# A change to a kernel

A Trainium2 kernel in raw Bass. Each change is traced through the code before it is run; then its result is given, and at the end why.

## The inputs

From the reference program:

~~~python
D_MODEL = 1024
BATCH = 1
SEQ = 128
DEPTH = 2
DEC_BATCH = 1
DEC_SEQ = 512
PAST_LEN = 128
GRID_W = 64
HEAD_DIM = 64
H_A = 4
H_B = 8
H_C = 8
KV_C = 2
NA_KH = 8
NA_KW = 16
ROPE_THETA = 10000.0
N_EXPERTS = 16
N_GROUPS = 4
EXPERTS_PER_GROUP = N_EXPERTS // N_GROUPS
TOP_K = 2
D_EXPERT = 256
Q_BLOCK = 128
N_BRANCH = 3
BRANCH_W = H_B * HEAD_DIM
LN_EPS = 1e-5
RMS_EPS = 1e-6
IN_SPLITS = (2 * H_A * HEAD_DIM, 2 * H_A * HEAD_DIM, H_A * 2 * HEAD_DIM,
             H_B * HEAD_DIM, H_B * HEAD_DIM, H_B * HEAD_DIM,
             H_C * HEAD_DIM, KV_C * HEAD_DIM, KV_C * HEAD_DIM)
V_PIECES = (2, 5, 8)
kernel_name = 'hybrid_diffusion_parallel_mixer_step'
~~~

The reference program's inputs, by name, type and shape:

~~~text
x_prompt: float32 [1, 128, 1024]
x_sample: float32 [1, 512, 1024]
c: float32 [1, 1024]
cache_a_k: float32 [1, 2, 128, 2, 4, 64]
cache_a_v: float32 [1, 2, 128, 4, 128]
cache_b_k: float32 [1, 2, 128, 8, 64]
cache_b_v: float32 [1, 2, 128, 8, 64]
cache_c_k: float32 [1, 2, 128, 2, 64]
cache_c_v: float32 [1, 2, 128, 2, 64]
c_ctx: float32 [1024]
w_mod: float32 [2, 1024, 6144]
b_mod: float32 [2, 6144]
w_in: float32 [2, 1024, 3840]
w_gate: float32 [2, 1024, 3072]
b_gate: float32 [2, 3072]
lam: float32 [2, 4, 64]
a_subln: float32 [2, 128]
rpb: float32 [2, 8, 15, 31]
c_qnorm: float32 [2, 64]
c_knorm: float32 [2, 64]
w_br: float32 [2, 3, 512, 1024]
w_o: float32 [2, 1024, 1024]
ln_g: float32 [2, 2, 1024]
ln_b: float32 [2, 2, 1024]
w_router: float32 [1024, 16]
router_bias: float32 [16]
moe_w1: float32 [2, 16, 1024, 256]
moe_w3: float32 [2, 16, 1024, 256]
moe_w2: float32 [2, 16, 256, 1024]
~~~

## The kernel

This version passes the check below. Parts that the changes do not touch are left out, as marked.

~~~python
import math
import numpy as np
import concourse.bass as bass
from concourse import mybir
from contextlib import ExitStack
D = 1024
KB = D // 128
DEPTH = 2
LAT = 4
NT = LAT + 1
CTX = LAT
TOK = NT * 128
# ... lines 13 to 130 left out
def build_kernel(nc, A, OUT):
# ... lines 132 to 141 left out
    with ctx:
# ... lines 143 to 204 left out
        lnst = area(26112, 16 * NT).rearrange("p (t a) -> p t a", t=NT)
# ... lines 206 to 209 left out
        h2 = area(13824, 2048).rearrange("p (s n) -> p s n", s=2)
        SH = area(15872, 2048).rearrange("p (v n) -> p v n", v=2)
        SC = area(24064, 2048).rearrange("p (v n) -> p v n", v=2)
# ... lines 213 to 244 left out
        def raw_logits(t):
            return ps[:, 5, 128:128 + NE] if t == CTX else ps[:, 4, NE * t:NE * t + NE]
# ... lines 247 to 289 left out
        h_out = [sem("expert_inputs_stored_0"), sem("expert_inputs_stored_1")]
# ... lines 291 to 297 left out
        v_h2, v_rt, v_hot, v_idx, v_nmr = sem("h2_ready"), sem("chosen_ready"), sem("slot_onehot_ready"), sem("slot_tokens_ready"), sem("mean_ready")
# ... lines 299 to 313 left out
        g_rs, g_mb, g_zero = sem("rstd_ready"), sem("bias_masked"), sem("kT_zeroed")
# ... lines 315 to 320 left out
            def step(self, ins, s, wait=True):
                ins.then_inc(s, 1)
                self.n[s.num] = self.n.get(s.num, 0) + 1
                if wait:
                    self.eng.wait_ge(s, self.n[s.num])
# ... lines 326 to 330 left out
        def kept_bank(layer, i):
            return 5 if layer == 0 and i == CTX else bank_of(i)
# ... lines 333 to 342 left out
        NEW_K = [i for i, (br, c, t) in enumerate(PU) if t == CTX and CHUNK_TYPE[c] in ("k", "kv") and not turned(c)]
# ... lines 344 to 390 left out
        def further_ranks(ch, j):
# ... lines 392 to 397 left out
            ch.step(nc.vector.tensor_scalar(rk, rk, ovf[:, 1, col], None, ALU.subtract), v_chain)
        def half_stats(ch, t, n):
            ch.step(nc.vector.bn_stats(lnst[:, t, 6 * n:6 * n + 6], x[:, t, 512 * n:512 * n + 512]), v_chain)
        def whole_stats(ch, t):
            ch.step(nc.vector.bn_aggr(lnst[:, t, 12:14], lnst[:, t, 0:12]), v_chain)
            ch.step(nc.vector.tensor_scalar(small[:, 32 + t:33 + t], lnst[:, t, 13:14], LN_EPS, None, ALU.add), v_lnv)
        def scale_power(pool, ch, t):
            pool.wait_ge(v_lnv, t + 1)
            ch.step(nc.gpsimd.tensor_tensor(lnst[:, t, 15:16], small[:, 32 + t:33 + t], half[:, 0:1], ALU.pow), g_rs)
# ... lines 407 to 477 left out
        for layer in range(DEPTH):
# ... lines 479 to 481 left out
            with nc.Block(no_gpsimd_drain=True) as block:
# ... lines 483 to 518 left out
                def _(pool):
# ... lines 520 to 543 left out
                    for br in range(3):
                        ns, vw = (4, 512) if br < 2 else (2, 128)
                        if br:
                            pool.wait_ge(pe_pv, ITEMS * br)
                        elif layer:
                            for t in range(NT):
                                pool.wait_ge(a_n, t + 1)
                            pool.dma_start(A["x_state"].rearrange("t p n -> p t n"), x[:]).then_inc(x_out, 16)
                        pool.dma_start(KT[:, 0:ns, 640:768], A["cache_kT"][layer, br][:, 0:ns, :]).then_inc(cache_k_in, 16)
                        pool.dma_start(V[:, 5, 0:vw], A["cache_v"][layer, br][:, 0:vw]).then_inc(cache_v_in, 16)
                        if br == 1:
                            if layer == 0:
                                pool.wait_ge(consts_in, 16 * len(names))
                            load_bias(0)
                            for lo in MB_ZERO:
                                ch.step(nc.gpsimd.memset(MB[:, :, lo:lo + 128], 0.0), g_zero)
                            if layer == 0:
                                zero_row = y_all[ZERO_ROW:ZERO_ROW + 1, :].rearrange("r (p n) -> (r p) n", p=8)
                                pool.dma_start(zero_row, MB[0:8, 0, MB_ZERO[0]:MB_ZERO[0] + 128]).then_inc(zero_out, 16)
                            for g in range(LAT):
                                masked_bias(0, g)
                            load_bias(1)
                        for c in CHUNKS[br]:
                            if c in (6, 7):
                                for t in range(NT):
                                    pool.wait_ge(v_sq, 5 + 5 * (c - 6) + t + 1)
                                    nh = 8 if c == 6 else 2
                                    powers(small[:, 8:8 + nh], small[:, 0:nh])
                            i = PU.index((br, c, CTX))
                            typ = CHUNK_TYPE[c]
                            if typ == "k" and turned(c):
                                pool.wait_ge(a_copy, AU.index(PU.index((br, c, units(c) - 1))) + 1)
                                pool.dma_start(OUT["bk"][layer].rearrange("p (b t) -> p b t", b=4), KT[:, :, LTOK:TOK]).then_inc(new_k_out, 16)
                                pool.wait_ge(new_k_out, 16 * (br + 1))
                            elif typ in ("k", "kv"):
                                q = QU.index(i)
                                if i in DU:
                                    pool.wait_ge(v_unit, DU.index(i) + 1)
                                else:
                                    pool.wait_ge(a_copy, AU.index(i) + 1)
                                if typ == "k":
                                    pool.dma_start(OUT["ak"][layer], tok[:, q % 2, 0:512]).then_inc(new_k_out, 16)
                                else:
                                    pool.dma_start(OUT["ck"][layer].rearrange("t (h d) -> t h d", h=2),
                                                   tok[:, q % 2, 0:256].rearrange("p (h a d) -> p h a d", h=2, a=2)[:, :, 0, :]).then_inc(new_k_out, 16)
                                pool.wait_ge(new_k_out, 16 * (br + 1))
                            if typ in ("v", "kv"):
                                pool.wait_ge(a_copy, AU.index(i) + 1)
                                pool.dma_start(OUT[("av", "bv", "cv")[br]][layer], V[:, CTX, 0:vw]).then_inc(new_v_out, 16)
                                pool.wait_ge(new_v_out, 16 * (br + 1))
                        if br == 0:
                            for u in range(5):
                                pool.wait_ge(v_sq, u + 1)
                                powers(small[:, 8:12], small[:, 0:4])
                        if br == 1:
                            for b in range(1, 4):
                                for g in range(LAT):
                                    masked_bias(b, g)
                                if b < 3:
                                    load_bias(b + 1)
                    pool.wait_ge(pe_pv, 3 * ITEMS)
                    pool.dma_start(rows[:], A["rows"][layer]).then_inc(rows_in, 16)
                    pool.wait_ge(mrow_out, 16 * 2 * STRIPS)
                    def spread(dst, q, s):
                        for v in range(2):
                            pool.dma_start(dst[:, v, :], A["mrows"][v, q].partition_broadcast(128)).then_inc(s, 16)
                    spread(G1, 0, g1_in)
                    if not last_layer:
                        pool.wait_ge(pe_mod, 5)
                    spread(SH, 1, g_in)
                    spread(SC, 2, g_in)
                    if not last_layer:
                        pool.wait_ge(v_z, 3 * KB)
                        pool.dma_start(par[:], A["par"][layer + 1]).then_inc(next_par_in, 16)
# ... lines 618 to 623 stand in the diff
                    pool.wait_ge(h_out[0], 16 * ((NT + 1) // 2))
                    pool.wait_ge(h_out[1], 16 * (NT // 2))
                    def gather_weights(e):
                        if e >= 3:
                            pool.wait_ge(v_y, e - 2)
                        pool.indirect_dma_start(out=slot_w[:, e, :], out_offset=None, in_=A["comb"],
                                                in_offset=bass.IndirectOffsetOnAxis(ap=idx[:, e:e + 1], axis=0)).then_inc(wg_in[e % 3], 16)
                    for e in range(NB):
                        pool.wait_ge(v_idx, e + 1)
                        if e >= 3:
# ... lines 634 to 640 stand in the diff
                            gather_weights(n)
                    for n in range(3):
                        pool.wait_ge(wg_in[n], 16 * len(range(n, NB, 3)))
                    for s in (cache_k_in, cache_v_in):
                        pool.wait_ge(s, 48)
                    pool.wait_ge(bias_in, 16 * 4)
                    pool.wait_ge(rows_in, 16)
                    if layer == 0:
                        pool.wait_ge(count_in, 16)
                        pool.wait_ge(consts_in, 16 * len(names))
                    pool.wait_ge(g_in, 16 * 4)
                    pool.wait_ge(g1_in, 16 * 2)
                    if layer:
                        pool.wait_ge(x_out, 16)
                    if not last_layer:
                        pool.wait_ge(next_par_in, 16)
                    pool.wait_ge(g2_in, 32)
                    for s in range(3):
                        pool.wait_ge(xg_in[s], 16 * len(range(s, NB, 3)))
                    if layer == 0:
                        pool.wait_ge(zero_out, 16)
                    pool.dma_reset(all_sems)
                    if last_layer:
                        for n in range(2):
                            pool.wait_ge(y_out[n], 16 * stores(layer, NE, n))
                        pool.wait_ge(v_x, NT)
                        pool.wait_ge(v_yrow, 2)
                        for t in range(EARLY):
                            fetch_last(pool, t)
                        pool.wait_ge(v_ov, 1)
                @block.tensor
                def _(pe):
                    piece, owed, waited = [0], [0], set()
                    by_pe = [i for i in range(n_pieces) if not summed_by_dve(layer, i)]
                    def take(kind, j=0):
                        i = by_pe[piece[0] + j]
                        assert pieces[i][1][0] == kind, (pieces[i], kind)
                        if i not in waited and i >= (PRELOADED if layer else 0):
                            waited.add(i)
                            pe.wait_ge(full[slot_of(layer, i)], 16 * loads_by(layer, i))
                        return ring[:, slot_of(layer, i), :]
                    def used(n):
                        owed[0] += n
                        piece[0] += n
                    def mm(out, w, m, start, stop, frees=True, **kw):
                        ins = nc.tensor.matmul(out, w, m, start=start, stop=stop, **kw)
                        if frees and owed[0]:
                            owed[0] -= 1
                            ins.then_inc(freed, 1)
                        return ins
                    n_mod = [0]
                    def mod_piece(n, ahead):
                        if n == 0 and n_mod[0]:
                            pe.wait_ge(a_mod, n_mod[0])
                        w = take("mod", ahead)
                        for j in range(STRIPS):
                            ins = mm if j < STRIPS - 1 else nc.tensor.matmul
                            last = ins(ps[32 * j:32 * j + 32, 6, :], cs[:, 2 * n + j // 2, :], w[:, 512 * j:512 * j + 512],
                                       start=n == 0, stop=n == KB // 2 - 1)
                        if n == KB // 2 - 1:
                            last.then_inc(pe_mod, 1)
                            n_mod[0] += 1
                    def sum_partials(g, acc):
                        pe.wait_ge(v_freed, KB * g)
                        if n_mod[0]:
                            pe.wait_ge(a_mod, n_mod[0])
                        for v in range(2):
                            for j in range(STRIPS):
                                last = nc.tensor.matmul(ps[32 * j:32 * j + 32, 6, :], unit_col[:, v, :], acc[v][:, 512 * j:512 * j + 512],
                                                        start=v == 0, stop=v == 1)
                        last.then_inc(pe_mod, 1)
# ... lines 712 to 727 left out
                    if layer == 0:
# ... lines 729 to 740 left out
                        transpose_x(CTX, 0)
                        pe.wait_ge(a_raw, NT)
                    def transpose_unit(q):
# ... lines 744 to 748 left out
                        if layer == 0 and q == 1:
                            pe.wait_ge(a_copy, AU.index(CTX) + 1)
# ... lines 751 to 756 left out
                    def first_units(h):
                        for t in range(NT):
                            if t == CTX:
# ... lines 760 to 775 left out
                    def project(br):
                        for n, c in enumerate(CHUNKS[br]):
                            if layer == 0 and br == 0 and n == 0:
                                for h in range(2):
                                    first_units(h)
                                continue
                            if layer and br == 0 and n == 0:
                                transpose_x(0, 4)
                            for t in range(units(c)):
# ... lines 785 to 793 left out
                                for k in range(KB):
# ... lines 795 to 804 left out
                                    if turned(c):
# ... lines 806 to 808 left out
                                        continue
# ... lines 810 to 847 left out
                    def scores(br, i):
                        if i == 0:
# ... lines 850 to 852 left out
                            for b in range(4):
                                for a in range(2):
                                    last = score_tile(br, b, a, CTX, ps[:, 2 * a, 128 * b:128 * b + 128], 512, 128)
# ... lines 856 to 901 left out
                    def mix_values(br, i):
# ... lines 903 to 907 left out
                        if i == 0:
                            for b in range(4):
                                if br == 0:
                                    last = nc.tensor.matmul(ps[:, 5, 128 * b:128 * b + 128], PT[:, 0, 128 * b:128 * b + 128],
                                                            V[:, CTX, 128 * b:128 * b + 128], start=True, stop=True)
                                else:
                                    for a in range(2):
                                        vh = 2 * b + a if br == 1 else b // 2
                                        last = nc.tensor.matmul(ps[64 * a:64 * a + 64, 5, 128 * b:128 * b + 128], V[:, CTX, 64 * vh:64 * vh + 64],
# ... lines 917 to 1005 left out
                    def router_strips(t):
                        for r in range(2):
                            pe.wait_ge(a_h2T, t + 1 + (t == CTX and r == 1))
                            if r == 0 and t:
                                pe.wait_ge(a_strip, t)
                            for j in range(STRIPS):
                                k = STRIPS * r + j
                                last = mm(ps[32 * j:32 * j + 32, 5, 0:128], wr_gain[:, int(t == CTX), k, :], hT[:, k, 128 * t:128 * t + 128],
# ... lines 1014 to 1128 left out
                def _(act):
# ... lines 1130 to 1148 left out
                    def modulate(t, first=0):
                        v = int(t == CTX)
# ... lines 1151 to 1158 left out
                    def norm_tile(t):
                        act.wait_ge(v_nmr, t + 1)
                        ch.step(nc.scalar.activation(x[:, t, :], x[:, t, :], ACT.Identity, scale=lnst[:, t, 15:16], bias=lnst[:, t, 14:15]), a_n)
                    if layer == 0:
# ... lines 1163 to 1168 left out
                        for t in range(NT):
                            if t == CTX:
# ... lines 1171 to 1173 left out
                        for h in range(2):
# ... lines 1175 to 1177 left out
                            modulate(CTX, KB // 2 * h)
# ... lines 1179 to 1198 left out
                    def project(br):
                        if br == 2:
                            act.wait_ge(new_k_out, 32)
                        for c in CHUNKS[br]:
                            for t in range(units(c)):
# ... lines 1204 to 1207 left out
                                if i in AU:
# ... lines 1209 to 1225 left out
                                    elif CHUNK_TYPE[c] in ("v", "kv"):
                                        if t == CTX and br:
# ... lines 1228 to 1251 left out
                            filled = upto
                            keep_unit(q)
                    def gates(br, hs):
                        for h in hs:
                            m, part = divmod(h, 2)
                            if br == 0 and h == 0:
                                act.wait_ge(v_lam, 3)
                            if br == 2 and h == 0:
                                act.wait_ge(v_z, 2 * KB)
                            if layer and br == 1 and h == 0:
                                act.wait_ge(x_out, 16)
                            act.wait_ge(pe_gate, 16 * br + h + 1)
                            ch.step(nc.scalar.activation(sg[br][:, m, 320 * part:320 * part + 320], ps[:, 6 + part, 0:320], ACT.Tanh,
                                                         scale=0.5, bias=bgate[:, 8 * br + m:8 * br + m + 1]), a_sg)
                    def exps(br, i):
                        act.wait_ge(v_max, max_done(br, i))
                        if i == 0:
                            ch.step(nc.scalar.activation(P[:, 0, :, 0:512], P[:, 0, :, 0:512], ACT.Exp), a_exp)
                            return
                        if i >= 2:
                            act.wait_ge(pe_pt, probs_ready(br, i - 2, chunks(br, i - 2) - 1))
                        n = 2 * (i % 8)
                        w = width(br, lat(i)[1])
                        for a in range(2):
                            dst = P[:, i % 2, a, 0:w]
                            src = dst if br == 1 else pair_score[:, a, :]
                            ins = nc.scalar.activation(dst, src, ACT.Exp, bias=nmax[:, n + a:n + a + 1], accum_out=rsum[:, n + a:n + a + 1])
                        ch.step(ins, a_exp)
                    def keep_probs(br, i, cs_):
                        for c in cs_:
                            act.wait_ge(pe_pt, probs_ready(br, i, c))
                            if c == 0 and i:
                                act.wait_ge(pe_pv, item(br, i))
                            if i and br == 0:
                                dst, src = PT[:, 0, :], flat(3, 640)
                            else:
                                w = 512 if i == 0 or br == 2 else width(br, lat(i)[1])
                                dst, src = PT[:, c, 0:w], ps[:, 3 + c, 0:w]
                            ch.step(nc.scalar.copy(dst, src), a_pt)
                    def keep_out(u):
                        act.wait_ge(pe_at, u + 1)
                        src = ps[:, 3, :]
                        dst = oT[:, :, 512:640] if u == 0 else oT[:, u - 1, 0:512]
                        ch.step(nc.scalar.copy(dst, src.rearrange("p (b t) -> p b t", b=4) if u == 0 else src), a_oT)
                    def attend(br):
                        for s in range(SLOT_COUNT):
                            if s:
                                gates(br, halves(br, s, 0))
                            if s:
                                keep_probs(br, s - 1, range(min(chunks(br, s - 1), 2)))
                            if s < ITEMS:
                                exps(br, s)
                            gates(br, [h for at in range(3) for h in halves(br, s, at) if s == 0 or at])
                            if br == 0 and s >= 3 and unit_done(s - 3) is not None:
                                keep_out(unit_done(s - 3))
                        if br == 0:
                            keep_out(4)
                    for br in range(3):
                        project(br)
                        if br == 2:
                            act.wait_ge(mrow_out, 16 * 2 * STRIPS)
                            for v in range(2):
                                with nc.allow_non_contiguous_dma(reason="columns of two rows"):
                                    act.dma_start(cols2[:, v], A["mrows"][v, 1:3].rearrange("q (k p) -> p q k", p=128)).then_inc(cols_in, 16)
                        attend(br)
                        if layer == 0 and br == 0:
                            for lo in range(NE + 1, NE + EXTRA, 4):
                                n = min(4, NE + EXTRA - lo)
                                act.dma_start(A["y_rows"][lo:lo + n], A["x"][0:n]).then_inc(y_init, 16)
                    def keep_strips(t):
                        act.wait_ge(pe_strip, t + 1)
                        if t >= 2:
# ... lines 1324 to 1330 stand in the diff
                    act.wait_ge(v_z, 3 * KB)
                    for t in range(NT):
                        act.dma_start(x[:, t, :], (A["x_state"] if layer else A["x"])[t]).then_inc(xt_in[t], 16)
                    for t in range(NT - 1):
                        store_h2(t)
                        act.wait_ge(pe_hT, 2 * t + 2)
                        ch.step(nc.scalar.copy(hT[:, :, 128 * t:128 * t + 128], flat(6, 1024).rearrange("p (k t) -> p k t", k=KB)), a_h2T)
                        if t:
                            keep_strips(t - 1)
                    keep_strips(NT - 2)
                    for n in range(2):
                        act.wait_ge(pe_hT, 2 * NT - 1 + n)
                        ch.step(nc.scalar.copy(hT[:, 4 * n:4 * n + 4, 128 * CTX:128 * CTX + 128], ps[:, 6 + n, :].rearrange("p (k t) -> p k t", k=4)), a_h2T)
                    keep_strips(NT - 1)
                    act.wait_ge(v_logit, 4)
                    ch.step(nc.scalar.activation(route[:, 0], logit, ACT.Tanh, scale=0.5), a_rt)
                    store_h2(NT - 1)
                    def keep_tokens(e):
                        act.wait_ge(pe_xg, e + 1)
                        if e >= 2:
                            act.wait_ge(pe_h, e - 1)
                        ch.step(nc.scalar.copy(xgT[:, e % 2].rearrange("p k t -> p (k t)"), flat(2, 1024)), a_xg)
                    def store_output(e):
                        act.wait_ge(v_y, e + 1)
                        act.dma_start(A["y_rows"][e], ysb[:, e % 2, :]).then_inc(y_out[e % 2], 16)
                    keep_tokens(0)
                    act.wait_ge(v_w, 1)
                    act.dma_start(A["comb"].rearrange("(t p) e -> p t e", p=128), route[:, 7]).then_inc(w_out, 16)
                    gates_ready = 2 + 10 + 2 + (2 if layer else 0)
                    for e in range(NB):
                        if e + 1 < NB:
                            keep_tokens(e + 1)
                        if e:
                            store_output(e - 1)
                        act.wait_ge(pe_h, e + 1)
                        if e:
                            act.wait_ge(v_he, e)
                        ch.step(nc.scalar.activation(sig.rearrange("p m t -> p (m t)"), ps[:, e % 2, 0:256], ACT.Tanh, scale=0.5), a_esg)
                        slot_gate(act, ch, e, gates_ready)
                    if not last_layer:
                        store_output(NB - 1)
                    else:
                        act.wait_ge(v_ov, 1)
                @block.vector
                def _(dve):
                    ch = Chain(dve)
                    V_ = nc.vector
                    def lambdas():
                        lv = lam.rearrange("p (a b n) -> p a b n", a=2, b=2)
                        lp = tmpA[:, 0:128].rearrange("p (a n) -> p a n", a=2)
                        ch.step(V_.tensor_tensor(lp, lv[:, :, 0], lv[:, :, 1], ALU.mult), v_lam)
                        ch.step(V_.reduce_sum(small[:, 0:2], lp, axis=AX.X), v_lam)
                        dve.wait_ge(a_lam, 1)
                        ch.step(V_.tensor_tensor(nlam[:], small[:, 3:4], small[:, 2:3], ALU.subtract), v_chain)
                        ch.step(V_.tensor_tensor(nlam[:], nlam[:], laminit[:, 0:1], ALU.subtract), v_chain)
                        ch.step(V_.tensor_scalar(subln, subln, laminit[:, 1:2], None, ALU.mult), v_chain)
                        ch.step(V_.tensor_scalar(bgate, bgate, 0.5, None, ALU.mult), v_lam)
                    def negated_mean(t):
                        dve.wait_ge(g_rs, t + 1)
                        ch.step(V_.tensor_scalar(lnst[:, t, 14:15], lnst[:, t, 12:13], lnst[:, t, 15:16], -1.0, ALU.mult, ALU.mult), v_nmr)
                    def modulate_half(t):
                        v = int(t == CTX)
                        dve.wait_ge(pe_xT, 2 * t + 2)
                        for k in range(KB // 2, KB):
                            ch.step(V_.tensor_scalar(hT[:, k, 128 * t:128 * t + 128], ps[:, 5, 128 * (k % 4):128 * (k % 4) + 128],
                                                     modcol[:, KB + k, v:v + 1], modcol[:, k, v:v + 1], ALU.mult, ALU.add), v_hT)
                    def scale_router(v):
                        shift, scale = cols2[:, :, 0, :], cols2[:, :, 1, :]
                        if v == 0:
                            dve.wait_ge(cols_in, 32)
                            both = lambda a: a.unsqueeze(1).to_broadcast([128, 2, KB])
                            ch.step(V_.tensor_tensor(shift, shift, both(bmod[:, 3 * KB:4 * KB]), ALU.add), v_wr)
# ... lines 1403 to 1471 left out
                    def unit(i):
# ... lines 1473 to 1497 left out
                        if t == CTX:
# ... lines 1499 to 1547 left out
                    def maxima(br, i):
                        dve.wait_ge(pe_score, item(br, i) + 1)
                        if i == 0:
# ... lines 1551 to 1555 left out
                            for a in range(2):
                                ins = V_.tensor_tensor(p4[:, a], s4[:, a], m2[:, a, :].unsqueeze(2).to_broadcast([128, 4, 128]), ALU.subtract)
# ... lines 1558 to 1642 left out
                            if br == 2 and 2 <= s <= ITEMS:
                                keep_third(s - 1)
                            if s < ITEMS:
                                finish(br, s)
                            if done is not None and br == 0:
                                norm_output(done)
                            if br == 2 and not last_layer and 1 <= s < ITEMS:
                                next_partials(s)
                    for br in range(3):
                        project(br)
                        attend(br)
                        for m in range(KB):
                            if br == 2 and m in (3, 4):
                                scale_router(m - 3)
                            dve.wait_ge(a_sg, 16 * br + 2 * m + 2)
                            dve.wait_ge(pe_br, KB * br + m + 1)
                            src = flat(6 * (m % 2), 640)
                            g = sg[br][:, m, :]
                            if br == 0:
                                ch.step(V_.scalar_tensor_tensor(g, g, 1.0, src, ALU.add, ALU.mult), v_z)
                            else:
                                ch.step(V_.scalar_tensor_tensor(g, g, 1.0, src, ALU.add, ALU.mult), v_chain)
                                ch.step(V_.tensor_tensor(zT[:, m, :], zT[:, m, :], g, ALU.add), v_z)
                    dve.wait_ge(rows_in, 16)
                    dve.wait_ge(g1_in, 16 * 2)
                    for v in range(2):
                        ch.step(V_.tensor_tensor(G1[:, v, :], G1[:, v, :], rows[:, 0, :], ALU.add), v_G)
                    if layer:
                        for k in (3, 4):
                            ch.step(V_.tensor_scalar(rows[:, k, :], rows[:, k, :], ALPHA, None, ALU.mult), v_G)
                    def second_modulation():
                        dve.wait_ge(g_in, 16 * 4)
                        for v in range(2):
                            ch.step(V_.tensor_tensor(SH[:, v, :], SH[:, v, :], rows[:, 1, :], ALU.add), v_G)
                            ch.step(V_.scalar_tensor_tensor(SC[:, v, :], SC[:, v, :], 1.0, rows[:, 2, :], ALU.add, ALU.add), v_G)
                            ch.step(V_.tensor_tensor(h2[:, v, :], rows[:, 6, :], SC[:, v, :], ALU.mult), v_G)
                            ch.step(V_.tensor_tensor(SH[:, v, :], SH[:, v, :], h2[:, v, :], ALU.add), v_G)
                            ch.step(V_.tensor_tensor(SC[:, v, :], SC[:, v, :], rows[:, 5, :], ALU.mult), v_G)
                    def offset_logits(t):
                        ch.step(V_.tensor_tensor(lnst[:, t, 14:15], lnst[:, t, 12:13], lnst[:, t, 15:16], ALU.mult), v_chain)
                        ch.step(V_.scalar_tensor_tensor(logit[:, t, :], wr_sum[:, 0, 0, :], lnst[:, t, 14:15], wr_sum[:, 1, 0, :], ALU.mult, ALU.add), v_chain)
                    def latent_logits():
                        raw = route[:, 1, 0:LAT, :]
                        dve.wait_ge(pe_rt, LAT)
                        ch.step(V_.tensor_tensor(raw, ps[:, 4, 0:LAT * NE].rearrange("p (t e) -> p t e", t=LAT),
                                                 lnst[:, 0:LAT, 15:16].to_broadcast([128, LAT, NE]), ALU.mult), v_logit)
                        ch.step(V_.tensor_tensor(logit[:, 0:LAT, :], logit[:, 0:LAT, :], raw, ALU.add), v_logit)
                    def context_logits():
                        dve.wait_ge(pe_rt, NT)
                        ch.step(V_.scalar_tensor_tensor(logit[:, CTX, :], wr_sum[:, 0, 1, :], lnst[:, CTX, 12:13], raw_logits(CTX), ALU.mult, ALU.add), v_logit)
                        dve.wait_ge(g_rs, normed + NT)
                        ch.step(V_.scalar_tensor_tensor(logit[:, CTX, :], logit[:, CTX, :], lnst[:, CTX, 15:16], wr_sum[:, 1, 1, :], ALU.mult, ALU.add), v_logit)
                    def scale_h2(t):
                        ch.step(V_.scalar_tensor_tensor(h2[:, t % 2, :], h2[:, t % 2, :], lnst[:, t, 15:16], SH[:, int(t == CTX), :], ALU.mult, ALU.add), v_h2)
                    second_modulation()
                    normed = NT if layer else 0
                    for t in range(NT):
                        v = int(t == CTX)
                        dve.wait_ge(xt_in[t], 16 if layer else 32)
                        if layer:
                            ch.step(V_.tensor_tensor(x[:, t, :], x[:, t, :], rows[:, 3, :], ALU.mult), v_chain)
                            ch.step(V_.tensor_tensor(x[:, t, :], x[:, t, :], rows[:, 4, :], ALU.add), v_chain)
                        for n in range(2):
                            i = 2 * t + n
                            dve.wait_ge(pe_y, i + 1)
                            cols = slice(512 * n, 512 * n + 512)
                            ch.step(V_.scalar_tensor_tensor(yg, ps[:, out_bank(i), :], 0.5, G1[:, v, cols], ALU.mult, ALU.mult), v_chain)
                            if layer:
                                ch.step(V_.tensor_tensor(x[:, t, cols], x[:, t, cols], yg, ALU.add), v_ln)
                            else:
                                ch.step(V_.scalar_tensor_tensor(x[:, t, cols], x[:, t, cols], ALPHA, yg, ALU.mult, ALU.add), v_ln)
                            half_stats(ch, t, n)
# ... lines 1715 to 1727 stand in the diff
                            ch.step(V_.tensor_copy(wr_sum[:, 1].rearrange("p v e -> p (v e)"), ps[:, 4, 160:192]), v_chain)
                            for u in range(2):
                                offset_logits(u)
                        if t in (2, 3):
                            offset_logits(t)
                        scale_h2(t)
                    dve.wait_ge(a_rt, 1)
                    def plane(k):
                        return route[:, k]
                    def tiny(k):
                        return route[:, 18 + k // 4, :, 4 * (k % 4):4 * (k % 4) + 4]
                    def op2(dst, a, b, op):
                        ch.step(V_.tensor_tensor(dst, a, b, op), v_chain)
                    def wide(a, n):
                        return a.to_broadcast([128, NT, n])
                    turned_, selv, m_, val, gap, lost = (plane(k) for k in range(6))
                    ch.step(V_.scalar_tensor_tensor(selv, turned_, 0.5, rbias[:].unsqueeze(1).to_broadcast([128, NT, NE]), ALU.mult, ALU.add), v_chain)
                    pairs = selv.rearrange("p t (q b) -> p t q b", b=2)
                    T = [tiny(k) for k in range(8)]
                    behind, place = (plane(15).rearrange("p t e -> p (t e)")[:, 20 * k:20 * k + 20].rearrange("p (t g) -> p t g", g=4) for k in range(2))
                    more, both_of = val[:, :, 0:8], val[:, :, 8:16]
                    op2(more, pairs[:, :, :, 0], pairs[:, :, :, 1], ALU.max)
                    op2(both_of, pairs[:, :, :, 0], pairs[:, :, :, 1], ALU.add)
                    more2, both2 = (a.rearrange("p t (g q) -> p t g q", q=2) for a in (more, both_of))
                    op2(T[4], more2[:, :, :, 0], more2[:, :, :, 1], ALU.add)
                    op2(T[5], both2[:, :, :, 0], both2[:, :, :, 1], ALU.max)
                    op2(T[4], T[4], T[5], ALU.max)
                    def of4(a, d):
                        return a.unsqueeze(d).to_broadcast([128, NT, 4, 4])
                    def beaten_by(a):
                        op2(gap.rearrange("p t (c j) -> p t c j", c=4), of4(a, 2), of4(a, 3), ALU.subtract)
                        op2(lost, gap, tie[:].unsqueeze(1).to_broadcast([128, NT, 16]), ALU.is_ge)
                        return lost.rearrange("p t (c j) -> p t c j", c=4)
                    ch.step(V_.reduce_max(behind.unsqueeze(3), beaten_by(T[4]), axis=AX.X), v_chain)
                    by_group = [a.rearrange("p t (g e) -> p (t g) e", g=4) for a in (m_, selv)]
                    masks = behind.rearrange("p t g -> p (t g)").unsqueeze(2).to_broadcast([128, 4 * NT, 4])
                    ch.step(V_.scalar_tensor_tensor(by_group[0], masks, FAR, by_group[1], ALU.mult, ALU.add), v_chain)
                    ch.step(V_.reduce_max(T[1].unsqueeze(3), m_.rearrange("p t (g e) -> p t e g", g=4), axis=AX.X), v_chain)
                    ch.step(V_.reduce_sum(place.unsqueeze(3), beaten_by(T[1]), axis=AX.X), v_chain)
                    ch.step(V_.tensor_scalar(place, place, 1.5, None, ALU.is_lt), v_chain)
                    ch.step(V_.tensor_tensor(selbf[:].rearrange("p t (g e) -> p t g e", g=4), of4(place, 2), of4(behind, 3), ALU.is_gt), v_rt)
                    both, w_, rank1, rk1, er = (plane(k) for k in (6, 7, 8, 9, 11))
                    score, top = plane(0), T[7][:, :, 0:1]
                    ch.step(V_.tensor_copy(both, selbf[:]), v_chain)
                    dve.wait_ge(pe_rank, 1)
                    rank = ps[:, 4, 0:NT * NE].rearrange("p (t e) -> p t e", t=NT)
                    ch.step(V_.scalar_tensor_tensor(rk1, rank, 1.0, both, ALU.add, ALU.mult), v_chain)
                    def slot_onehot(e):
                        if e >= 2:
                            dve.wait_ge(pe_idx, e - 1)
                        if e == NE:
                            further_ranks(ch, 0)
                            ch.step(V_.tensor_tensor(hot[:, e % 2], route[:, 13, :, 0:1].to_broadcast([128, NT, 128]),
                                                     iota1[:].unsqueeze(1).to_broadcast([128, NT, 128]), ALU.is_equal), v_hot)
                            return
                        ch.step(V_.tensor_tensor(hot[:, e % 2], rk1[:, :, e:e + 1].to_broadcast([128, NT, 128]),
                                                 iota1[:].unsqueeze(1).to_broadcast([128, NT, 128]), ALU.is_equal), v_hot)
                    def slot_tokens(e):
                        dve.wait_ge(pe_idx, e + 1)
                        ch.step(V_.reduce_sum(small_i[:, 0:1], ps[:, 6, 0:2], axis=AX.X), v_chain)
                        if e == NE and last_layer:
                            block_tokens(ch, own_tokens, ps[:, 6, 0:3])
                        ch.step(V_.tensor_copy(idx[:, e:e + 1], small_i[:, 0:1]), v_idx)
                        context_flags(ch, e)
                    slot_onehot(0)
                    slot_tokens(0)
                    slot_onehot(1)
                    slot_tokens(1)
                    slot_onehot(2)
                    slot_tokens(2)
                    slot_onehot(3)
                    ch.step(V_.tensor_scalar(score, score, 0.5, 0.5, ALU.mult, ALU.add), v_chain)
# ... lines 1800 to 1836 left out
                    else:
                        delta = ovq[:, 5, 0:NE]
                        of1 = [v.rearrange("p (e b) -> p e b", b=nb)[:, :, 0] for v in (a, flag)]
                        op2(delta, of1[0], of1[1], ALU.subtract)
                        op2(delta, delta, ebase[:, 1, :], ALU.subtract)
# ... lines 1842 to 1847 left out
                    op2(T[0][:, :, 0:1], T[0][:, :, 0:1], T[0][:, :, 1:2], ALU.subtract)
# ... lines 1849 to 1864 left out
                    for e in range(NB):
# ... lines 1866 to 1884 left out
                        if 3 <= e < 3 + NT:
                            t = e - 3
                            ch.step(V_.scalar_tensor_tensor(x[:, t, :], x[:, t, :], lnst[:, t, 12:13], rows[:, 5, :], ALU.subtract, ALU.mult), v_chain)
                            ch.step(V_.scalar_tensor_tensor(x[:, t, :], x[:, t, :], lnst[:, t, 15:16], rows[:, 6, :], ALU.mult, ALU.add), v_x)
# ... lines 1889 to 2000 left out
        with nc.Block(no_gpsimd_drain=True) as block:
# ... lines 2002 to 2008 left out
            def _(pool):
                ch = Chain(pool)
                def last_power(t):
                    pool.wait_ge(f_var, t + 1)
                    ch.step(nc.gpsimd.tensor_tensor(lnst[:, t, 15:16], small[:, 32 + t:33 + t], half[:, 0:1], ALU.pow), f_rs)
# ... lines 2014 to 2035 left out
            def _(act):
                ch = Chain(act)
                def squares(t):
                    act.wait_ge(f_mean, t + 1)
                    ch.step(nc.scalar.activation(area(5120, 1024), x[:, t, :], ACT.Square, bias=lnst[:, t, 14:15], accum_out=lnst[:, t, 13:14]), f_sq)
# ... lines 2041 to 2043 left out
            def _(dve):
                ch = Chain(dve)
                def summed(t):
# ... lines 2047 to 2049 left out
                    ch.step(nc.vector.scalar_tensor_tensor(x[:, t, :], x[:, t, :], 1.0, flat(lo, 1024), ALU.mult, ALU.add, accum_out=lnst[:, t, 12:13]), f_chain)
                    ch.step(nc.vector.tensor_scalar(lnst[:, t, 14:15], lnst[:, t, 12:13], -1.0 / D, None, ALU.mult), f_mean)
                def variance(t):
                    dve.wait_ge(f_sq, t + 1)
                    ch.step(nc.vector.tensor_scalar(small[:, 32 + t:33 + t], lnst[:, t, 13:14], 1.0 / D, LN_EPS, ALU.mult, ALU.add), f_var)
                def centred(t):
                    ch.step(nc.vector.scalar_tensor_tensor(x[:, t, :], x[:, t, :], lnst[:, t, 14:15], rowsF[:, 0, :], ALU.add, ALU.mult), f_chain)
                def scaled(t):
                    dve.wait_ge(f_rs, t + 1)
                    ch.step(nc.vector.scalar_tensor_tensor(x[:, t, :], x[:, t, :], lnst[:, t, 15:16], rowsF[:, 1, :], ALU.mult, ALU.add), f_x)
# ... lines 2060 to 2234 left out
~~~

## The check

Each version is built for the chip and then run in the instruction-level simulator with its race detector on. The run must end, and the outputs must be finite and agree with the reference within bounds. A version can fail by a data race, a semaphore race, a deadlock, NaN or inf, wrong values, a read of memory that it has not written, or a refusal by the build. The simulator fills memory that was never written with NaN and refuses most reads of bytes that still belong to an earlier tile.

## Change 1, to the kernel above

~~~diff
--- before.py
+++ after.py
@@ -618,6 +618,11 @@
                     for t in range(NT):
                         pool.wait_ge(v_lnv, (NT if layer else 0) + t + 1)
                         ch.step(nc.gpsimd.tensor_tensor(lnst[:, t, 15:16], small[:, 32 + t:33 + t], half[:, 0:1], ALU.pow), g_rs)
+                    pool.wait_ge(h_out[CTX % 2], 16 * (CTX // 2))
+                    last_h2 = h2[:, CTX % 2, :]
+                    ch.step(nc.gpsimd.tensor_scalar(last_h2, x[:, CTX, :], lnst[:, CTX, 12:13], lnst[:, CTX, 15:16], ALU.subtract, ALU.mult), g_rs)
+                    ch.step(nc.gpsimd.tensor_tensor(last_h2, last_h2, SC[:, 1, :], ALU.mult), g_rs)
+                    ch.step(nc.gpsimd.tensor_tensor(last_h2, last_h2, SH[:, 1, :], ALU.add), g_rs)
                     def gather(e, s):
                         pool.indirect_dma_start(out=xg[:, s, :], out_offset=None, in_=A["h_rows"],
                                                 in_offset=bass.IndirectOffsetOnAxis(ap=idx[:, e:e + 1], axis=0)).then_inc(xg_in[s], 16)
@@ -634,7 +639,7 @@
                             pool.wait_ge(pe_xg, e - 2)
                         gather(e, e % 3)
                         if e == 2:
-                            pool.wait_ge(v_h2, NT)
+                            pool.wait_ge(v_h2, NT - 1)
                             spread(G2, 3, g2_in)
                             pool.wait_ge(w_out, 16)
                         for n in range(3) if e == 2 else range(e, e + (e > 2)):
@@ -1324,7 +1329,10 @@
                             act.wait_ge(pe_rt, t - 1)
                         ch.step(nc.scalar.copy(strips[:, t % 2, :], ps[:, 5, 0:128]), a_strip)
                     def store_h2(t):
-                        act.wait_ge(v_h2, t + 1)
+                        if t == CTX:
+                            act.wait_ge(g_rs, (NT if layer else 0) + NT + 3)
+                        else:
+                            act.wait_ge(v_h2, t + 1)
                         act.dma_start(A["h_rows"][128 * t:128 * t + 128, :], h2[:, t % 2, :]).then_inc(h_out[t % 2], 16)
                     if not last_layer:
                         keep_mod(6)
@@ -1715,13 +1723,13 @@
                         whole_stats(ch, t)
                         if t == CTX:
                             latent_logits()
+                        if t == CTX:
+                            context_logits()
+                            continue
                         if t >= 2:
                             dve.wait_ge(h_out[t % 2], 16 * (t // 2))
                         ch.step(V_.scalar_tensor_tensor(h2[:, t % 2, :], x[:, t, :], lnst[:, t, 12:13], SC[:, v, :], ALU.subtract, ALU.mult), v_chain)
-                        if t == CTX:
-                            context_logits()
-                        else:
-                            dve.wait_ge(g_rs, normed + t + 1)
+                        dve.wait_ge(g_rs, normed + t + 1)
                         if t == 1:
                             dve.wait_ge(pe_wr, 1)
                             ch.step(V_.tensor_scalar(wr_sum[:, 0].rearrange("p v e -> p (v e)"), ps[:, 4, 128:160], -1.0, None, ALU.mult), v_chain)
~~~

### Trace

1. The hunks, in order.
- Hunk 1: Pool, after the five rstd powers, waits on `h_out[0]`, then computes `h2[:, 0, :]` for tile 4 in three steps counted on `g_rs`. It reads `x[:, 4, :]`, `lnst[:, 4, 12]`, `lnst[:, 4, 15]`, `SC[:, 1]` and `SH[:, 1]`.
- Hunk 2: the wait before `spread(G2, 3, g2_in)` falls from `v_h2 >= 5` to 4.
- Hunk 3: ACT's `store_h2(4)` waits on `g_rs` at `(NT if layer else 0) + NT + 3`.
- Hunk 4: at tile 4, DVE does `latent_logits()`, `context_logits()`, then `continue`. Its `h_out` wait, `h2` product and `scale_h2(4)` go away.

2. Arithmetic. Before: `h2 = (x - mean) * SC`, then `scale_h2` gives `h2 * rstd + SH`. After: `(x - mean) * rstd`, times SC, plus SH. The results are equal up to rounding. `v = int(t == CTX)` was 1, and the new lines use index 1 of both SC and SH. The slot is `CTX % 2` = 0, and `store_h2(4)` reads `h2[:, 0, :]`. The values match.

3. Operand legality. All operands come from `area(...)` views or x in SBUF, so Pool touches no PSUM. The two pointer scalars, `lnst[:, 4, 12:13]` and `lnst[:, 4, 15:16]`, are columns of one tensor and share a dtype. Subtract, mult and add are ordinary arithmetic, and the shapes are all [128, 1024]. The two tensor_tensor steps run exactly in place, each element at its own address. The Trainium skill's GPSIMD page describes elementwise work of this kind as slower there, not forbidden. Nothing printed suggests a refusal.

4. Are Pool's inputs complete? Tile 4's power waits `v_lnv >= normed + 5`, and that increment is the second step of `whole_stats(ch, 4)`. On DVE, the x writes, `half_stats` and `bn_aggr` come before it, each a `step` with a wait. `second_modulation()` ran before the loop, each step waited, so SH and SC are final. `lnst[:, 4, 15]` is Pool's own result, closed by the wait in its `step`. The new steps also wait on each other, which meets the GPSIMD page's warning that consecutive Pool instructions are not a barrier.

5. Slot reuse. Slot 0 carries tiles 0, 2 and 4. Pool waits `h_out[0] >= 16 * (4 // 2)` = 32. Only the stores of tiles 0 and 2 can have raised it, since the store of 4 comes after Pool's write, so 32 cannot be met by another increment. DVE's writes to slot 0 for tile 2 precede `v_h2` = 3, ACT's wait, the store, and then 32. DVE at tile 3 writes slot 1 only. The slot is safe.

6. Counts on `g_rs`. Layer 0: five powers give 5, and the new steps give 6, 7 and 8. ACT waits 0 + 5 + 3 = 8. Layer 1: if the norm at the layer's start gives 5, the powers give 10 and the new steps 13; ACT waits 5 + 5 + 3 = 13. Is the count local to a layer? `negated_mean` waits `t + 1` and the later lines wait `normed + t + 1`, which only makes sense if the count restarts per layer. The count kept by `Chain` also starts anew with each block. DVE's waits of `normed + NT` in `context_logits` name 5 and 10, reached before the new steps, so they keep their meaning. One engine does every increment in the printed code, in waited order.

7. Counts on `v_h2`. DVE now makes four, for tiles 0 to 3. ACT waits 1 to 4 there, and Pool waits `NT - 1` = 4. Does PE wait for 5? Its code between lines 917 and 1128 is partly left out. The router algebra (`raw_logits` combined with `-wr_sum * mean`, scaled later by rstd) shows that the transposed tile is raw x, not h2, so no need for the fifth count is visible. `v_logit` still gets 2 + 2 = 4, as ACT requires.

8. Is there a cycle? Pool now stops for 32 on `h_out[0]`.
- This needs ACT's `store_h2(2)`, which needs `scale_h2(2)` on DVE.
- That needs `g_rs >= normed + 3`, which Pool issued before the new wait.
- DVE at tile 3 needs `h_out[1] >= 16`, from the store of tile 1, and `g_rs` at normed + 4, also already issued.
- ACT's loop between stores waits for `pe_hT`, `pe_strip` and `pe_rt`, driven from x and the strips.
- ACT's `store_h2(4)` follows `v_logit >= 4`, which DVE reaches without the new Pool result, then waits for 8 or 13.
- Pool then waits `h_out[0] >= 48` and `h_out[1] >= 32`, the totals for three and two stores.

The chain ends and no edge points back.

9. `spread(G2, 3, g2_in)`: the old wait for 5 ordered DVE's last reads of SH, SC and h2 before this DMA. Now DVE's reads for tiles 0 to 3 are covered by `v_h2 >= 4`, and tile 4's reads are Pool's own completed steps. Pool has also waited `v_idx >= 3` by e = 2, which lies after `context_logits()` in DVE's program. If G2 lies over any of these, it is ordered.

10. x of tile 4 is rewritten by DVE at e = 7 in each layer's expert work: `x[:, t, :], ... rows[:, 5, :]` with t = 4. Can this overtake Pool's read? Every gather is issued after the three Pool steps and the `h_out` waits. Results of early experts depend on those gathers, and DVE's expert loop follows them, though its exact waits in 1866 to 1884 are left out. `lnst[:, 4, 12]` and column 15 are only read afterwards in the printed lines of the same layer's block. No fault is seen here.

11. What lost its implicit order? DVE no longer finishes SH and SC before its routing work, so a DVE routing write lying over floats 15872 to 17920 or 24064 to 26112 would now race with Pool. h2 itself (13824 to 15872) was already read by the asynchronous store of tile 4, so an overlay there needed a wait before too. The placements of `hot`, `route`, `ovq` and G2 are in the left-out lines 206 to 244 and cannot be checked. `lnst` starts at 26112, exactly where SC ends, so it does not overlap.

12. Removed waits. DVE dropped `h_out[0] >= 32` together with the write that it guarded; the same wait stands on Pool. Pool still waits for the totals of `h_out` before `dma_reset`. The last `g_rs` increments are waited by Pool and by ACT, so no increment is loose at the block's end. Both engines touching SBUF at once costs port time only, by the SBUF page of the Trainium skill.

13. Weighing: counts, slot and values all close. The riskiest new access is Pool's read of `SC[:, 1, :]` and `SH[:, 1, :]` while DVE runs on into routing. Their production is closed by `pool.wait_ge(v_lnv, (NT if layer else 0) + t + 1)`, and G2's overwrite by Pool's own program order with waited steps. An overlay by a DVE routing buffer remains an open route to a race, and no printed line shows one. The forecast is a pass.

Verdict before the run: it passes the check (chance of passing: 77 in 100).

### Result

The version passed the check. It also gave the right result on a Trainium2 chip.

## Why change 1 passed

A near version deadlocked:

~~~text
DeadlockException: Deadlock detected!
simulate(): machine quiescent with 8 timeline(s) still parked — deadlock:
  Core 0: DVE waits for PL, PL waits for DVE.
  The program has branches, so an instruction said to be still to come may never run.
  Core 0: DVE is stuck at I-7693 (TensorTensor, kernel.py:1885): second_gate_loaded (Sem187) is 0 and must be >= 32. PL I-564 (DMACopy, kernel.py:609) would add 16, but PL is stuck at it; 3 more instructions would add to it.
[cut]
~~~

From that version to this one:

~~~diff
--- before.py
+++ after.py
@@ -640,5 +640,5 @@
                         gather(e, e % 3)
                         if e == 2:
-                            pool.wait_ge(v_h2, NT)
+                            pool.wait_ge(v_h2, NT - 1)
                             spread(G2, 3, g2_in)
                             pool.wait_ge(w_out, 16)
~~~

The place most likely to break was Pool's count on `v_h2`. DVE's loop now hits `continue` at `t == CTX`, so `scale_h2` runs only for t = 0 to 3. `v_h2` therefore ends each layer at 4, and Pool builds tile 4 itself on `g_rs`. The line that keeps this right is `pool.wait_ge(v_h2, NT - 1)`, which asks for 4.

The near version kept `pool.wait_ge(v_h2, NT)`, asking for 5. Its message shows `second_gate_loaded` (the name likely of `g2_in`) at 0 where DVE needs 32, and Pool stuck at the DMACopy that would add the first 16. That copy is likely the first of `spread(G2, 3, g2_in)`. Three more would add, which fits two copies in each of two layers and a stall in layer 0. The message does not print the semaphore on which Pool waits; the one differing line names it.

The rule comes from the code: a wait may not exceed the increments its producer still makes. Lowering it exposes nothing in the printed lines: tile 4's reads of `SH` and `SC` are now Pool's own steps, each waited, before `spread(G2, ...)`. The other consumer, `store_h2(CTX)`, waits `g_rs` at 8 in layer 0 and 13 in layer 1, which is five or ten powers plus three steps.

The trace in hindsight. The forecast was right. Step 7 decided it: DVE makes four `v_h2` increments and Pool asks for four. It did not spell out that the old 5 would have stalled Pool. Steps 5, 6 and 8 recount correctly: 32 on `h_out[0]`, then 8 or 13 on `g_rs`, and totals of 48 and 32. Steps 7, 10 and 11 rested partly on left-out lines: PE's waits, DVE's expert waits and the placement of the routing buffers. The simulator pass settles those doubts for its own run. The chip run gave the right result but does not by itself prove every ordering.

To carry over. When one tile's work moves to another engine, recount the old semaphore's increments per layer, make each wait that needs that tile's work wait for the new engine's increments, and lower every other wait that asked for the full count, then check that the new engine's own order covers the reads that the old wait protected.
